# A change to a kernel

A Trainium2 kernel in Tile. Each change is traced through the code before it is run; then its result is given, and at the end why.

## The inputs

From the reference program:

~~~python
D_MODEL = 1024
BATCH = 1
SEQ = 512
DEPTH = 1
PLE_DIM = 256
EPS = 1e-6
GLA_HEADS = 4
GLA_DK = D_MODEL // 2 // GLA_HEADS
GLA_DV = D_MODEL // GLA_HEADS
GLA_RANK = 16
GLA_TAU = 16.0
GLA_CHUNK = 64
GLA_QK_W = GLA_HEADS * GLA_DK
GLA_V_W = GLA_HEADS * GLA_DV
ATT_GROUPS = ((128, 1), (512, 4), (2048, 16))
ATT_HEADS_PER_GROUP = 4
ATT_HEAD_DIM = 128
N_ATT_GROUPS = len(ATT_GROUPS)
N_ATT_HEADS = N_ATT_GROUPS * ATT_HEADS_PER_GROUP
ATT_W = ATT_HEADS_PER_GROUP * ATT_HEAD_DIM
ATT_BLOCK = 128
REL_BUCKETS = 32
REL_MAX_DIST = 2048
D_FF = 4 * D_MODEL
NEG_INF = -1e30
SPLIT_SIZES = (GLA_QK_W, GLA_QK_W, GLA_V_W, GLA_V_W, GLA_RANK,
               N_ATT_GROUPS * 3 * ATT_W, 2 * D_MODEL)
IN_COLS = sum(SPLIT_SIZES)
kernel_name = "hybrid_gla_dilated_attn_gated_block"
_drawn_inputs = setup_inputs
def setup_inputs(seed: int = 0) -> dict:
    key = jax.random.key(seed)
    ks = jax.random.split(key, 20)
    def nrm(k, shape, scale):
        return jax.random.normal(k, shape, jnp.float32) * scale
    return {
        "x": nrm(ks[0], (BATCH, SEQ, D_MODEL), 1.0),
        "p": nrm(ks[1], (DEPTH, BATCH, SEQ, PLE_DIM), 1.0),
        "ln1": 1.0 + nrm(ks[2], (DEPTH, D_MODEL), 0.02),
        "w_in": nrm(ks[3], (DEPTH, D_MODEL, IN_COLS), D_MODEL ** -0.5),
        "w_a2": nrm(ks[4], (DEPTH, GLA_RANK, GLA_QK_W), GLA_RANK ** -0.5),
        "b_a": nrm(ks[5], (DEPTH, GLA_QK_W), 0.1),
        "gla_gn": 1.0 + nrm(ks[6], (DEPTH, GLA_V_W), 0.02),
        "w_o_gla": nrm(ks[7], (DEPTH, GLA_V_W, D_MODEL), GLA_V_W ** -0.5),
        "w_o_attn": nrm(ks[8], (DEPTH, ATT_W, D_MODEL), ATT_W ** -0.5),
        "w_out": nrm(ks[9], (DEPTH, D_MODEL, D_MODEL), D_MODEL ** -0.5),
        "ln2": 1.0 + nrm(ks[10], (DEPTH, D_MODEL), 0.02),
        "w_mlp1": nrm(ks[11], (DEPTH, D_MODEL, D_FF), D_MODEL ** -0.5),
        "w_mlp2": nrm(ks[12], (DEPTH, D_FF, D_MODEL), D_FF ** -0.5),
        "ln3": 1.0 + nrm(ks[13], (DEPTH, D_MODEL), 0.02),
        "w_pp": nrm(ks[14], (DEPTH, PLE_DIM, D_MODEL), PLE_DIM ** -0.5),
        "w_pg": nrm(ks[15], (DEPTH, D_MODEL, D_MODEL), D_MODEL ** -0.5),
        "rel_bias": nrm(ks[16], (REL_BUCKETS, N_ATT_HEADS), 0.5),
        "ln_f": 1.0 + nrm(ks[17], (D_MODEL,), 0.02),
    }
def setup_inputs(seed=0):
    import zlib
    import numpy as np
    out = dict(_drawn_inputs(seed))
    spreads = {}
    factors = {'ln1': 4.029,
     'b_a': 3.896,
     'gla_gn': 8.0,
     'ln2': 12.282,
     'ln3': 200.0,
     'ln_f': 23.689,
     'rel_bias': 2.988,
     'p': 8.0,
     'w_pp': 8.0,
     'w_pg': 8.0}
    for name, (base, spread) in spreads.items():
        noise = np.random.default_rng([zlib.crc32(name.encode()), seed]).standard_normal(out[name].shape)
        drawn = base * np.exp(spread * noise) if base else spread * noise
        out[name] = __import__('jax').numpy.asarray(drawn.astype(out[name].dtype))
    for name, factor in factors.items():
        out[name] = (out[name] * factor).astype(out[name].dtype)
    return out
~~~

## The kernel

This version passes the check below. Parts that the changes do not touch are left out, as marked.

~~~python
import math
from contextlib import ExitStack
import numpy as np
import concourse.bass as bass
import concourse.tile as tile
from concourse import mybir
from concourse._compat import with_exitstack
F32 = mybir.dt.float32
F32R = mybir.dt.float32r
I32 = mybir.dt.int32
AF = mybir.ActivationFunctionType
OP = mybir.AluOpType
AX = mybir.AxisListType
PSUM = bass.MemoryType.PSUM
DRAM = bass.MemoryType.DRAM
P = 128
T = 512
D = 1024
KC = D // P
EPS = 1e-6
NEG = -1e30
HD_SCALE = 128 ** -0.5
NS = 3
GQ, GK, GV, GR, GHA, ATT, GATE = 0, 512, 1024, 2048, 3072, 3088, 7696
def att_col(g, which):
    return ATT + (g * 3 + which) * 512
QUADS = ("quad", "quadt")
def weight_units():
    u = []
    def fm(name, src, col, n, row=0):
        for j in range(n):
            u.append((f"{name}.{j}", "fm", src, row, col + j * P))
    def tm(name, src, col):
        for i in range(4):
            u.append((f"{name}.{i}", "tm", src, i * 2 * P, col))
    fm("q0", "w_in", att_col(0, 0), 4)
    u = u[NS:]
    def quad(name, src, col, kind="quad"):
        for m, k in ((0, 0), (1, 0), (1, 1), (0, 1)):
            u.append((f"{name}.A{m + 1}{k + 1}", kind, src, k, col + m * (P if kind == "quad" else 256)))
    fm("k0", "w_in", att_col(0, 1), 4)
    fm("q1", "w_in", att_col(1, 0), 4)
    fm("k1", "w_in", att_col(1, 1), 4)
    quad("q2", "w_in", att_col(2, 0))
    quad("k2", "w_in", att_col(2, 1))
    tm("v1", "w_in", att_col(1, 2))
    tm("v2", "w_in", att_col(2, 2))
    quad("v0", "w_in", att_col(0, 2), "quadt")
    quad("gq", "w_in", GQ)
    quad("gk", "w_in", GK)
    quad("gv0", "w_in", GV, "quadt")
    for j in range(4):
        u.append((f"oa.{j}", "half", "w_o_attn", 0, j * 2 * P))
    quad("r0", "w_in", GR)
    quad("r1", "w_in", GR + 512)
    quad("gv1", "w_in", GV + 512, "quadt")
    for i in range(2):
        quad(f"gb{i}", "w_in", GATE + D + i * 512)
    for i in range(2):
        quad(f"ga{i}", "w_in", GATE + i * 512)
    fm("og", "w_o_gla", 0, 8)
    fm("wo", "w_out", 0, 8)
    for q in range(8):
        quad(f"m1q{q}", "w_mlp1", q * 512)
    for sub in range(2):
        for kk in range(16):
            u.append((f"m2s{sub}.{kk}", "tm", "w_mlp2", kk * 2 * P, sub * 512))
    for j in range(2):
        u.append((f"pp{j}.0", "tm", "w_pp", 0, j * 512))
    for j in range(2):
        tm(f"pg{j}", "w_pg", j * 512)
    return u
UNITS = weight_units()
UNIT = {u[0]: i for i, u in enumerate(UNITS)}
STAGES = (("A11", "B11", "a"), ("S1", "T1", "c"), ("S2", "T2", "a"), ("A22", "T4", "d"), ("S3", "T3", "a"),
          ("A12", "B21", "b"), ("S4", "B22", "c"))
BEGIN = {0: (((0, 0), "a"),), 1: (((1, 1), "c"),), 2: (((0, 1), "a"),), 3: (((1, 0), "d"),)}
END = {4: (((1, 1), "a"), ((1, 0), "a")), 5: (((0, 0), "b"),), 6: (((0, 1), "c"),)}
def operand_order():
    names = []
    for name, kind, *_ in UNITS:
        if kind not in QUADS:
            names.append(name)
        elif name.endswith("A11"):
            names += [f"{name[:-3]}{a}" for a, _, _ in STAGES]
    return names
OPERANDS = operand_order()
OPERAND = {n: i for i, n in enumerate(OPERANDS)}
C_LN2, C_LN3, C_BA, C_GN, C_LN1, C_LO, C_N = 0, 8, 16, 20, 28, 36, 38
W0, W12 = 384, 256
NU, NW, PIECE, WAYS = 69, 5, 8, 2
NRAW = 6
NWARM = 8
@with_exitstack
def block_kernel(ctx, tc, xT, ws, pT, wts, wha, wa2, vec, lnf, rel, onehot, ident_d, mask_d, out):
    nc = tc.nc
    V, S, TE, SY, GP = nc.vector, nc.scalar, nc.tensor, nc.sync, nc.gpsimd
    const = ctx.enter_context(tc.tile_pool(name="const", bufs=1))
    wst = ctx.enter_context(tc.tile_pool(name="wst", bufs=NRAW))
    wsp = ctx.enter_context(tc.tile_pool(name="wsp", bufs=1))
    st = ctx.enter_context(tc.tile_pool(name="st", bufs=2))
    ar = ctx.enter_context(tc.tile_pool(name="ar", bufs=NU))
    mm = ctx.enter_context(tc.tile_pool(name="mm", bufs=4, space=PSUM))
    sm = ctx.enter_context(tc.tile_pool(name="sm", bufs=4, space=PSUM))
    dr = ctx.enter_context(tc.tile_pool(name="dr", bufs=1, space=DRAM))
    ctx.enter_context(tc.manual_schedule())
    def u32(name="u"):
        return ar.tile([P, T], F32, tag="u", name=name)
    def u32r(name="ur"):
        return ar.tile([P, T], F32R, tag="u", name=name)
    def mmt():
        return mm.tile([P, T], F32, tag="mm", name="mmt")
    def smt():
        return sm.tile([P, T], F32, tag="sm", name="smt")
    side, later = [], []
    def step():
        if later:
            later.pop(0)()
        if side:
            g = side.pop(0)
            if next(g, "end") != "end":
                side.insert(min(WAYS - 1, len(side)), g)
    def drain():
        while side or later:
            step()
    ready, raw = {}, {}
    done = [-3]
    def load(name):
        w = wst.tile([P, 1024], F32, tag="w", name="w")
        SY.dma_start(w, wts[UNIT[name]])
        return w
    def prepare(i):
        name = OPERANDS[i]
        if name in UNIT and UNITS[UNIT[name]][1] not in QUADS:
            raw[name] = load(name)
            return
        q, what = name.rsplit(".", 1)
        def t(x):
            return raw[f"{q}.{x}"]
        if what == "A11":
            for x in ("A11", "A21", "A22"):
                raw[f"{q}.{x}"] = load(f"{q}.{x}")
        elif what == "S1":
            w = raw[name] = wst.tile([P, 1024], F32, tag="w", name="w")
            V.tensor_tensor(w, t("A21"), t("A22"), op=OP.add)
        elif what == "S2":
            V.tensor_tensor(t("A21"), t("A11"), t("A21"), op=OP.subtract)
            raw[f"{q}.S3"] = t("A21")
            V.tensor_tensor(t("A11"), t("S1"), t("A11"), op=OP.subtract)
            raw[name] = t("A11")
        elif what == "A22":
            raw[f"{q}.A12"] = load(f"{q}.A12")
        elif what == "S4":
            V.tensor_tensor(t("S2"), t("A12"), t("S2"), op=OP.subtract)
            raw[name] = t("S2")
    def fetch(upto):
        while done[0] < min(upto, len(OPERANDS) - 1):
            i = done[0] = done[0] + 1
            if i >= 0:
                w, hi = ready[OPERANDS[i]]
                lo = wsp.tile([P, 1024], F32R, tag="lo", name="lo", bufs=NW - 1)
                V.tensor_tensor(lo, w, hi.bitcast(F32), op=OP.subtract)
                ready[OPERANDS[i]] = (hi, lo)
            if 0 <= i + 1 < len(OPERANDS):
                w = raw[OPERANDS[i + 1]]
                hi = wsp.tile([P, 1024], F32R, tag="hi", name="hi", bufs=NW)
                S.activation(hi, w, AF.Copy)
                ready[OPERANDS[i + 1]] = (w, hi)
            if 0 <= i + 2 < len(OPERANDS):
                prepare(i + 2)
    def weight(name, ahead=NW - 3):
        fetch(OPERAND[name] + ahead)
        return ready[name]
    def run(mms, n=PIECE, shared=False):
        for i in range(0, len(mms), n):
            for o, l, r, a, b in mms[i:i + n]:
                TE.matmul(o, lhsT=l, rhs=r, start=a, stop=b, skip_group_check=shared)
            step()
    def three(ps, pairs):
        res, n = [], len(pairs)
        for i, ((lh, ll), (rh, rl)) in enumerate(pairs):
            res += [(ps, lh, rh, i == 0, False), (ps, lh, rl, False, False), (ps, ll, rh, False, i == n - 1)]
        return res
    def cols(t, c):
        return t[0][:, c], t[1][:, c]
    def fm(name, rhs, off=0, w=None, ps=None):
        w = w or weight(name)
        ps = ps or mmt()
        run(three(ps, [(cols(w, slice(off + i * P, off + (i + 1) * P)), rhs[i]) for i in range(len(rhs))]))
        return ps
    def tmaj(name, lhs, evac, cls=False, tts=range(4)):
        n = len(lhs) // 2
        for i in range(n):
            weight(f"{name}.{i}", 0)
        for tt in tts:
            tok = slice(tt, T, 4) if cls else slice(tt * P, (tt + 1) * P)
            ps = mmt()
            mms = three(ps, [(cols(lhs[k], tok), cols(ready[f"{name}.{k // 2}"], slice((k % 2) * 512, (k % 2 + 1) * 512)))
                             for k in range(len(lhs))])
            if tt < 3:
                run(mms)
            else:
                for i in range(n):
                    run(mms[6 * i:6 * i + 6])
                    fetch(OPERAND[f"{name}.{n - 1}"] + i + 1 + (NW - 2 - n if n < 4 else 0))
            evac(tt, ps)
    HT = T // 2
    def halves(t):
        return slice(t * HT, (t + 1) * HT)
    def strassen(name, xo, finish, tm=False, scale=1.0, extra=None):
        bank, sums = {}, {}
        def stage(op, xname, b):
            wh, wl = weight(f"{name}.{op}")
            fresh = b not in bank
            if fresh:
                bank[b] = mmt()
            mms = []
            for pr in range(4):
                xh, xl = xo(xname, pr)
                for n in range(2):
                    o = bank[b][:, halves(n)]
                    if tm:
                        c, r = slice(n * P, (n + 1) * P), slice(pr * 256, (pr + 1) * 256)
                        three = ((xh[:, c], wh[:, r]), (xl[:, c], wh[:, r]), (xh[:, c], wl[:, r]))
                    else:
                        c = slice((2 * pr + n) * P, (2 * pr + n + 1) * P)
                        three = ((wh[:, c], xh), (wh[:, c], xl), (wl[:, c], xh))
                    for i, (l, r) in enumerate(three):
                        mms.append((o, l, r, fresh and not mms, pr == 3 and i == 2))
            run(mms, shared=True)
        def begin(c, b):
            def go():
                sums[c] = u32()
                S.activation(sums[c], bank[b], AF.Copy, scale=scale)
            later.insert(0, go)
        def end(c, b):
            later.append(lambda: finish(*c, sums[c], bank[b]))
        for i, s in enumerate(STAGES):
            stage(*s)
            for c, b in BEGIN.get(i, ()):
                begin(c, b)
            for c, b in END.get(i, ()):
                end(c, b)
            if extra:
                extra(i)
    def add(s, ps, scale=None):
        if scale is None:
            V.tensor_tensor(s, s, ps, op=OP.add)
        else:
            V.scalar_tensor_tensor(out=s, in0=ps, scalar=scale, in1=s, op0=OP.mult, op1=OP.add)
    def split_hi(x, col=None):
        hi = u32r()
        if col is None:
            S.activation(hi, x, AF.Copy)
        else:
            S.activation(hi, x, AF.Copy, scale=col)
        return hi
    def split_lo(x, hi, col=None):
        lo = u32r()
        if col is None:
            V.tensor_tensor(lo, x, hi.bitcast(F32), op=OP.subtract)
        else:
            V.scalar_tensor_tensor(out=lo, in0=x, scalar=col, in1=hi.bitcast(F32), op0=OP.mult, op1=OP.subtract)
        return hi, lo
    def split(x, col=None):
        return split_lo(x, split_hi(x, col), col)
    def split_later(x, res, j):
        def first():
            hi = split_hi(x)
            later.append(lambda: res.__setitem__(j, split_lo(x, hi)))
        later.append(first)
    def rsqrt(r, ms, n):
        v = st.tile([P, n], F32, tag=f"rv{n}", name="rv", bufs=4)
        V.tensor_scalar(v, ms, EPS, None, op0=OP.add)
        GP.tensor_tensor(r, v, mh[:, 0:n], op=OP.pow)
    def square(x):
        t = u32()
        S.activation(t, x, AF.Square, scale=1.0 / 32.0)
        return t
    def rms_tok(acc):
        ps = smt()
        for i in range(4):
            TE.matmul(ps[:, i:i + 1], lhsT=acc[:, i * P:(i + 1) * P], rhs=ones[:, 0:1], start=True, stop=True)
        r = const.tile([P, 4], F32, name="rtok", bufs=3)
        rsqrt(r, ps[:, 0:4], 4)
        return r
    def rms_gen(acc, res, wait=0, gap=0):
        for _ in range(wait):
            yield
        r = rms_tok(acc[0])
        for _ in range(gap):
# ... lines 292 to 296 left out
        for _ in range(2 + gap):
# ... lines 298 to 301 left out
        bc = const.tile([P, T], F32, tag="rstd", name="rstd", bufs=2)
        S.activation(bc, pb, AF.Copy)
        res += [r, bc, pb]
    assert D == 32 * 32
    mh = const.tile([P, 4], F32, name="mh")
    V.memset(mh, -0.5)
    warm = const.tile([P, 4], F32, name="warm")
# ... lines 309 to 317 left out
    ident = const.tile([P, P], F32, name="ident")
    SY.dma_start(ident, ident_d)
    cv = const.tile([P, C_N], F32, name="cv")
    SY.dma_start(cv, vec)
    whs = const.tile([P, KC, 32], F32, name="whs")
    SY.dma_start(whs, wha)
    ones = const.tile([P, P], F32, name="ones")
    GP.memset(ones, 1.0)
    ones_r = const.tile([P, P], F32R, name="ones_r")
    S.activation(ones_r, ones, AF.Copy)
    pw = smt()
    for _ in range(NWARM):
        TE.matmul(pw[:, 0:P], lhsT=ones, rhs=ones, start=True, stop=True)
    rst = u32()
    GP.memset(rst, 1.0)
    GP.memset(rst[:, ::64], 0.0)
    xsr = []
    acc, sq = None, None
    q0ps = [mmt() for _ in range(NS)]
    for k in range(KC):
        x, ln = xr[k], wr[k][:, NS * P:NS * P + 1]
        hi, lo = u32r(), u32r()
        c = slice(0, NS * P)
        S.activation(hi[:, c], wr[k][:, c], AF.Copy)
        xh = split_hi(x, ln)
        V.tensor_tensor(lo[:, c], wr[k][:, c], hi[:, c].bitcast(F32), op=OP.subtract)
        xsr.append(split_lo(x, xh, ln))
        if k == 1:
            acc = sq
        elif k > 1:
            V.tensor_tensor(acc, acc, sq, op=OP.add)
        sq = square(x)
        xh, xl = xsr[k]
        for i in range(NS):
# ... lines 352 to 354 left out
            TE.matmul(q0ps[i], lhsT=lo[:, c], rhs=xh, start=False, stop=k == KC - 1)
    V.tensor_tensor(acc, acc, sq, op=OP.add)
    for k in range(KC):
        V.tensor_scalar(whs[:, k, :], whs[:, k, :], wr[k][:, NS * P:NS * P + 1], None, op0=OP.mult)
    fetch(0)
    norm1, low, zin = [], [], []
    mask = const.tile([P, P], I32, name="mask")
    WB = W0 + 2 * W12
    bias0, bias12 = [], []
    xn, xs, tx = [], [None] * KC, {}
    def renorm():
        for j in range(KC + 1):
            if j < KC:
                t = u32()
                V.scalar_tensor_tensor(out=t, in0=xr[j], scalar=cv[:, C_LN1 + j:C_LN1 + j + 1], in1=norm1[1],
                                       op0=OP.mult, op1=OP.mult)
                xn.append((t, split_hi(t)))
            if j:
                xs[j - 1] = split_lo(*xn[j - 1])
            yield
    def xsums():
        for g in range(2):
            t1, t2, t3, t4 = (u32() for _ in range(4))
            for p in range(2):
                x0, x1 = (xn[4 * g + 2 * p + k][0] for k in range(2))
                o = halves(p)
                V.tensor_tensor(t1[:, o], x0[:, halves(1)], x0[:, halves(0)], op=OP.subtract)
                V.tensor_tensor(t2[:, o], x1[:, halves(1)], t1[:, o], op=OP.subtract)
                yield
                V.tensor_tensor(t3[:, o], x1[:, halves(1)], x0[:, halves(1)], op=OP.subtract)
                V.tensor_tensor(t4[:, o], x1[:, halves(0)], t2[:, o], op=OP.subtract)
                yield
            names, ts, hi = ("T1", "T2", "T3", "T4"), (t1, t2, t3, t4), [split_hi(t1)]
            for i in range(4):
                if i < 3:
                    hi.append(split_hi(ts[i + 1]))
                tx[names[i], g] = split_lo(ts[i], hi[i])
                yield
    def xs_op(name, pr):
        if name in ("B11", "B21", "B22"):
            return cols(xs[2 * pr + int(name[1]) - 1], halves(int(name[2]) - 1))
        return cols(tx[name, pr // 2], halves(pr % 2))
    def setup():
        yield from rms_gen([acc], norm1)
        side.append(renorm())
        GP.dma_start(mask, mask_d)
        wa = u32()
        GP.dma_start(wa, wa2)
        ra = u32()
        V.memset(ra[0:33, 0:12], NEG)
        GP.dma_start(ra[0:32, 0:12], rel)
        ohs = []
        for o, w in ((0, W0), (W0, 2 * W12)):
            oh = u32()
            GP.dma_start(oh[0:33, 0:w], onehot[:, o:o + w])
            ohs.append(oh)
        yield
# ... lines 412 to 416 left out
        V.tensor_tensor(ha, pha, norm1[1], op=OP.mult)
        yield
        wb = u32r()
        wah = split_hi(wa)
        V.tensor_scalar(wa, wa, cv[:, C_LO:C_LO + 1], None, op0=OP.mult)
        V.scalar_tensor_tensor(out=wb, in0=wah.bitcast(F32), scalar=cv[:, C_LO + 1:C_LO + 2], in1=wa,
                               op0=OP.mult, op1=OP.add)
        zin.extend([wb, split(ha)])
        yield
        yield
        yield from decay()
        c_dram = dr.tile([4, WB], F32, name="c_dram")
        for g, (o, w) in enumerate(((0, W0), (W0, W12), (W0 + W12, W12))):
            pc = smt()
            oh = ohs[0] if g == 0 else ohs[1][:, (g - 1) * W12:g * W12]
            TE.matmul(pc[0:4, 0:w], lhsT=ra[0:33, 4 * g:4 * g + 4], rhs=oh[0:33, 0:w], start=True, stop=True)
            cs = u32()
            V.tensor_copy(cs[0:4, 0:w], pc[0:4, 0:w])
            GP.dma_start(c_dram[:, o:o + w], cs[0:4, 0:w])
            yield
        cb_dram = dr.tile([4, P, WB], F32, name="cb_dram")
        for h in range(4):
            GP.dma_start(cb_dram[h], c_dram[h:h + 1, :].to_broadcast([P, WB]))
        yield
        for h in range(4):
            base = cb_dram[h]
            def band(o, w):
                return bass.AP(tensor=base.tensor, offset=base.offset + o + 127, ap=[[WB - 1, P], [1, w]])
            bt = u32()
            bias0.append(bt[:, 0:256])
            bias12.append(bt[:, 256:512])
            GP.dma_start(bt[:, 0:256], band(0, 256))
            for g in (0, 1):
                GP.dma_start(bt[:, 256 + g * P:256 + (g + 1) * P], band(W0 + g * W12, P))
        yield
    def cm(ap):
        return ap.rearrange("p (m c) -> p c m", c=4)
    def c3(ap):
        return ap.rearrange("p (c m) -> p c m", c=4)
    def qk0_evac(ps, scale):
        o = u32()
        V.scalar_tensor_tensor(out=o, in0=ps, scalar=scale, in1=norm1[1], op0=OP.mult, op1=OP.mult)
        return o
    def qk_cls(name, scale):
        res = []
        for j in range(4):
            o, ps = u32(), fm(f"{name}.{j}", xs)
            S.activation(c3(o), cm(ps), AF.Copy, scale=scale)
            res.append(o)
        return res
    def heads(name, scale, cls=False):
        res = [u32() for _ in range(4)]
        def finish(m, t, s, ps):
            for n in range(2):
                o, a, b = res[2 * n + m], s[:, halves(n)], ps[:, halves(n)]
                if cls:
                    o, a, b = c3(o)[:, :, t * 64:(t + 1) * 64], cm(a), cm(b)
                else:
                    o = o[:, halves(t)]
                if scale == 1.0:
                    V.tensor_tensor(o, a, b, op=OP.add)
                else:
                    V.scalar_tensor_tensor(out=o, in0=b, scalar=scale, in1=a, op0=OP.mult, op1=OP.add)
        strassen(name, xs_op, finish, scale=scale)
        return res
    def values(name, parts=False):
        res = {}
        def finish(m, t, s, ps):
            add(s, ps)
            res[m, t] = s
            if parts:
                split_later(s, res, (m, t))
        strassen(name, xs_op, finish, tm=True)
        return res
    def vproj(name):
        res = []
        def evac(tt, ps):
            o = u32()
            S.activation(o, ps, AF.Copy)
            res.append(o)
        tmaj(name, xs, evac, True)
        return res
    def softmax(ps, n0, bias, nm, sums, col, prob):
        p3 = ps.rearrange("p (a k) -> p a k", a=2)
        q3 = prob.rearrange("p (a k) -> p a k", a=2)
        if n0:
            for a, s in ((0, n0), (1, 0)):
                V.tensor_tensor(q3[:, a, s:], p3[:, a, s:], bias[:, s:], op=OP.add)
                V.tensor_reduce(nm[:, col + a:col + a + 1], q3[:, a, s:], axis=AX.X, op=OP.max, negate=True)
        else:
            V.tensor_tensor(q3, p3, bias[:, None, :].to_broadcast([P, 2, 256]), op=OP.add)
            V.tensor_reduce(nm[:, col:col + 2], q3, axis=AX.X, op=OP.max, negate=True)
        def exps():
            for a, s in ((0, n0), (1, 0)):
                S.activation(q3[:, a, s:], q3[:, a, s:], AF.Exp, bias=nm[:, col + a:col + a + 1],
                             accum_out=sums[:, col + a:col + a + 1])
        later.append(exps)
    st12 = const.tile([P, 2, 16], F32, name="st12")
    st0 = const.tile([P, 2, 16], F32, name="st0")
    sn = const.tile([P, 2, 16], F32, name="sn")
    p12, p0 = [], []
    def scores12():
        for h in range(4):
            for cp in range(2):
                ps = smt()
                for a in range(2):
                    c = slice((2 * cp + a) * P, (2 * cp + a + 1) * P)
                    TE.matmul(ps[:, a * 256:a * 256 + P], lhsT=q1[h][:, c], rhs=k1[h][:, c], start=True, stop=True)
                    TE.matmul(ps[:, a * 256 + P:a * 256 + 256], lhsT=q2[h][:, c], rhs=k2[h][:, c],
                              start=True, stop=True)
                yield
                pr = u32()
                softmax(ps, 0, bias12[h], st12[:, 0, :], st12[:, 1, :], h * 4 + cp * 2, pr)
                p12.append(pr)
        yield
        yield
        s_dram = dr.tile([8, T], F32, name="s_dram")
        GP.dma_start(s_dram.rearrange("r (m c) -> m r c", c=4), st12.rearrange("p s (h c) -> p (s h) c", c=4))
        s_row = u32()
        GP.dma_start(s_row[0:32, 0:P], s_dram.rearrange("r (b t) -> (r b) t", b=4))
        for _ in range(6):
            yield
        pst = smt()
        TE.transpose(pst[:, 0:32], s_row[0:32, 0:P], ident[0:32, 0:32])
        yield
        V.tensor_copy(sn.rearrange("p a b -> p (a b)"), pst[:, 0:32])
    def scores0():
        for h in range(4):
            for bp in range(2):
                ps = smt()
                for a in range(2):
                    b = 2 * bp + a
                    lo = 0 if b else P
                    TE.matmul(ps[:, a * 256 + lo:a * 256 + 256], lhsT=q0[h][:, b * P:(b + 1) * P],
                              rhs=k0[h][:, (b - 1) * P + lo:(b + 1) * P], start=True, stop=True)
                yield
                pr = u32()
                softmax(ps, P if bp == 0 else 0, bias0[h], st0[:, 0, :], st0[:, 1, :], h * 4 + bp * 2, pr)
                p0.append(pr)
    cn0 = const.tile([P, 16], F32, name="cn0")
    cc = const.tile([P, 4, 4], F32, name="cc")
    def weights():
        def small(name):
            return st.tile([P, 16], F32, tag=name, name=name, bufs=1)
        nmx, e0, e1, e2, dn, cn1 = (small(n) for n in ("nmx", "e0", "e1", "e2", "dn", "cn1"))
        V.tensor_tensor(nmx, st0[:, 0, :], sn[:, 0, :], op=OP.min)
        V.tensor_tensor(e0, nmx, st0[:, 0, :], op=OP.subtract)
        V.tensor_tensor(e1, nmx, sn[:, 0, :], op=OP.subtract)
        S.activation(e0, e0, AF.Exp)
        S.activation(e1, e1, AF.Exp)
# ... lines 567 to 569 left out
        V.tensor_tensor(dn, e1, sn[:, 1, :], op=OP.mult)
        V.tensor_tensor(dn, dn, e2, op=OP.add)
        V.reciprocal(dn, dn)
        V.tensor_tensor(cn0, e0, dn, op=OP.mult)
        V.tensor_tensor(cn1, e1, dn, op=OP.mult)
# ... lines 575 to 580 left out
        k_dram = dr.tile([4, T], F32, name="k_dram")
        GP.dma_start(k_dram.rearrange("h (b t) -> (h b) t", b=4), ct[0:16, 0:P])
        GP.dma_start(cc, k_dram.rearrange("h (m c) -> m h c", c=4))
        for _ in range(4):
            yield
    oa = [None] * 4
    def v0_tile(b, h):
        c = b % 2 * 256 + h % 2 * P
        return v0[h // 2, b // 2][:, c:c + P]
    def pv(h):
        hs = slice(h * P, (h + 1) * P)
        def scaled(pr, col, lo):
            for a in range(2):
                V.tensor_scalar(pr[:, a * 256 + lo[a]:a * 256 + 256], pr[:, a * 256 + lo[a]:a * 256 + 256],
                                col[a], None, op0=OP.mult)
# ... lines 596 to 631 left out
        V.tensor_tensor(cm(u0), c3(pu), cm(u0), op=OP.add)
        split_later(u0, oa, h)
    gb_ = []
    def decay():
        for h in range(4):
            pz = smt()
            c = slice(h * P, (h + 1) * P)
            for i, r in enumerate(zin[1]):
                TE.matmul(pz, lhsT=zin[0][:, c], rhs=r, start=i == 0, stop=i == 1)
            yield
            ba = cv[:, C_BA + h:C_BA + h + 1]
            t, la, b = u32(), u32(), u32()
            S.activation(t, pz, AF.Abs, bias=ba)
            V.tensor_scalar(la, pz, ba, 0.0, op0=OP.add, op1=OP.min)
            def logs(t=t):
                S.activation(t, t, AF.Exp, scale=-1.0)
                S.activation(t, t, AF.Ln, bias=1.0)
            def scan(t=t, la=la, b=b):
                V.tensor_tensor(la, la, t, op=OP.subtract)
                V.tensor_tensor_scan(b, rst, la, 0.0, op0=OP.mult, op1=OP.add)
            later.extend([logs, scan])
            gb_.append(b)
    def v8(ap):
        return ap.rearrange("p (n c) -> p n c", c=64)
    og, ons_ = [None] * KC, [None] * 4
    def mm3(o, l, lc, r, start, stop):
        for i, (a, b) in enumerate(((0, 0), (0, 1), (1, 0))):
            TE.matmul(o, lhsT=l[a][:, lc], rhs=r[b], start=start and i == 0, stop=stop and i == 2)
    def gla(h):
# ... lines 661 to 664 left out
        S.activation(e, b, AF.Exp, scale=1.0 / 16.0)
# ... lines 666 to 670 left out
        dec = st.tile([P, 8], F32, tag=f"dec{h}", name="dec", bufs=1)
        dab = st.tile([P, 4], F32, tag=f"dab{h}", name="dab", bufs=1)
        V.tensor_copy(dec, e[:, 63::64])
        V.tensor_tensor(q, q, e, op=OP.mult)
# ... lines 675 to 681 left out
        V.tensor_tensor(kx, k, ex, op=OP.mult)
        V.tensor_tensor(k, k, ea, op=OP.mult)
# ... lines 684 to 726 left out
        V.scalar_tensor_tensor(out=s[2], in0=s[1], scalar=dab[:, 1:2], in1=pu[:, 256:512], op0=OP.mult, op1=OP.add)
# ... lines 728 to 730 left out
        V.scalar_tensor_tensor(out=s[3], in0=s[2], scalar=dab[:, 2:3], in1=pu[:, 0:256], op0=OP.mult, op1=OP.add)
# ... lines 732 to 738 left out
        for half in range(2):
            sq.append(st.tile([P, 2], F32, tag="gsq", name="gsq", bufs=4))
            r.append(st.tile([P, 2], F32, tag="grs", name="grs", bufs=4))
            on.append(u32())
        def outs(half):
            po.append(smt())
            for a in range(2):
                p = 2 * half + a
                c = slice(p * P, (p + 1) * P)
                o = po[half][:, a * 256:(a + 1) * 256]
                mm3(o, atr, c, vh[p], True, p == 0)
                if p:
                    mm3(o, qps, c, (ss[p][:, 0:256], ss[p][:, 256:512]), False, True)
        def sums(half):
            for a in range(2):
                c = slice(a * 256, (a + 1) * 256)
                S.activation(on[half][:, c], po[half][:, c], AF.Square, scale=1.0 / 16.0,
                             accum_out=sq[half][:, a:a + 1])
        def scaled(half):
            for a in range(2):
                c = slice(a * 256, (a + 1) * 256)
                S.activation(on[half][:, c], po[half][:, c], AF.Copy, scale=r[half][:, a:a + 1])
        outs(0)
        yield
        sums(0)
        outs(1)
        yield
        rsqrt(r[0], sq[0], 2)
        sums(1)
        yield
        scaled(0)
# ... lines 770 to 773 left out
    def gla_out(h):
        for f in range(2):
            j = 2 * h + f
            pts = smt()
            for p in range(4):
                TE.transpose(pts[:, p * P:(p + 1) * P],
                             ons_[h][p // 2][:, (p % 2) * 256 + f * P:(p % 2) * 256 + (f + 1) * P], ident)
            yield
            V.scalar_tensor_tensor(out=rg[j], in0=pts, scalar=cv[:, C_GN + j:C_GN + j + 1], in1=rg[j],
                                   op0=OP.mult, op1=OP.mult)
            split_later(rg[j], og, j)
    side.append(setup())
    q0t = fm("q0.3", xsr, ps=smt())
    q0 = [qk0_evac(p, HD_SCALE) for p in q0ps + [q0t]]
    k0 = [qk0_evac(fm(f"k0.{j}", xsr), 1.0) for j in range(4)]
    drain()
    side.append(scores0())
    side.append(xsums())
    q1 = qk_cls("q1", HD_SCALE)
    k1 = qk_cls("k1", 1.0)
    drain()
    q2 = heads("q2", HD_SCALE, True)
    k2 = heads("k2", 1.0, True)
    drain()
    side.append(scores12())
    v1 = vproj("v1")
    v2 = vproj("v2")
    drain()
    side.append(weights())
    v0 = values("v0")
    drain()
    side.extend(pv(h) for h in range(4))
    gq = heads("gq", HD_SCALE)
    gk = heads("gk", 1.0)
    gv = [values("gv0", True)]
    drain()
    side.extend(gla(h) for h in range(2))
    y_dram = dr.tile([KC, P, T], F32, name="y_dram")
    for j in range(KC):
        y = u32()
        S.activation(y, fm(None, oa, (j % 2) * 512, weight(f"oa.{j // 2}")), AF.Copy)
        GP.dma_start(y_dram[j], y)
    rg, tb, ga = [], [], []
    def gates(name, i, res, make):
        new = [u32() for _ in range(4)]
        res.extend(new)
        def finish(m, t, s, ps):
            add(s, ps)
            later.append(lambda: make([4 * i + 2 * n + m for n in range(2)], [new[2 * n + m][:, halves(t)] for n in range(2)], s, t))
        strassen(f"{name}{i}", xs_op, finish)
    def silu(js, outs, s, t):
        g = u32()
        S.activation(g, s, AF.Sigmoid)
        def mult():
            for n in range(2):
                V.tensor_tensor(outs[n], s[:, halves(n)], g[:, halves(n)], op=OP.mult)
        later.append(mult)
    def sigmoid(js, outs, s, t):
        for n in range(2):
            S.activation(outs[n], s[:, halves(n)], AF.Sigmoid)
    for i in range(2):
        gates("r", i, rg, silu)
    gv.append(values("gv1", True))
    while later:
        later.pop(0)()
    side.extend(gla(h) for h in range(2, 4))
    side.extend(gla_out(h) for h in range(4))
    for i in range(2):
        gates("gb", i, tb, sigmoid)
    def merge(j):
        y = u32()
        GP.dma_start(y, y_dram[j])
        def mult():
            V.tensor_tensor(tb[j], tb[j], y, op=OP.mult)
        return mult
    while later:
        later.pop(0)()
    later.extend(merge(j) for j in range(KC))
    for i in range(2):
        gates("ga", i, ga, sigmoid)
    drain()
    mix = [None] * KC
    for j in range(KC):
        py = fm(f"og.{j}", og)
        V.tensor_tensor(ga[j], py, ga[j], op=OP.mult)
        V.tensor_tensor(tb[j], tb[j], ga[j], op=OP.add)
        if j < KC - 1:
            split_later(tb[j], mix, j)
        else:
            mix[j] = split(tb[j])
    drain()
    xx = []
    for j in range(KC):
        t = u32()
        GP.dma_start(t, xT[j * P:(j + 1) * P, :])
        xx.append(t)
    def normed(j, col, res, acc):
        x, c = xx[j], cv[:, col + j:col + j + 1]
        def first():
            hi, sq = split_hi(x, c), square(x)
            def second():
                res[j] = split_lo(x, hi, c)
                if j:
                    V.tensor_tensor(acc[0], acc[0], sq, op=OP.add)
                else:
                    acc.append(sq)
            later.append(second)
        later.append(first)
    acc1, norm2 = [], []
    blk, xop = [None, None], {}
    def operand(name, g, x):
        xop[name, g] = split(x)
    def x1_tile(j):
        x, c = xx[j], cv[:, C_LN2 + j:C_LN2 + j + 1]
        g, p, k = j // 4, j % 4 // 2, j % 2
        def first():
            if blk[g] is None:
                blk[g] = [[u32(), u32()], [u32(), u32()]]
            for t in range(2):
                V.tensor_scalar(blk[g][k][t][:, halves(p)], x[:, halves(t)], c, None, op0=OP.mult)
            sq = square(x)
            if j:
                V.tensor_tensor(acc1[0], acc1[0], sq, op=OP.add)
            else:
                acc1.append(sq)
        def left():
            (b11, b12), _ = blk[g]
            operand("B11", g, b11)
            t1 = u32()
            V.tensor_tensor(t1, b12, b11, op=OP.subtract)
            operand("T1", g, t1)
            blk[g].append(t1)
        names, srcs, his = ("T2", "T4", "T3", "B21", "B22"), [], []
        def sums():
            (_, b12), (b21, b22), t1 = blk[g]
            t2, t3, t4 = u32(), u32(), u32()
            V.tensor_tensor(t2, b22, t1, op=OP.subtract)
            his.append(split_hi(t2))
            V.tensor_tensor(t4, b21, t2, op=OP.subtract)
            V.tensor_tensor(t3, b22, b12, op=OP.subtract)
            srcs.extend((t2, t4, t3, b21, b22))
        def splits(i):
            def go():
                if i < 4:
                    his.append(split_hi(srcs[i + 1]))
                xop[names[i], g] = split_lo(srcs[i], his[i])
            return go
        return [first] + {2: [left], 3: [sums] + [splits(i) for i in range(5)]}.get(j % 4, [])
    for j in range(KC):
        ps = fm(f"wo.{j}", mix)
        V.tensor_tensor(xx[j], xx[j], ps, op=OP.add)
        later.extend(x1_tile(j))
    while len(later) > 5:
        step()
    side.append(rms_gen(acc1, norm2, 6, 2))
    hid = [None] * 32
    def x1_op(name, pr):
        return cols(xop[name, pr // 2], halves(pr % 2))
    def quad(q):
        def finish(m, t, s, ps):
            add(s, ps)
            def scale():
                o = s.rearrange("p (n t) -> p n t", n=2)
                V.scalar_tensor_tensor(out=o, in0=o, scalar=0.0,
                                       in1=norm2[1][:, None, halves(t)].to_broadcast([P, 2, HT]),
                                       op0=OP.max, op1=OP.mult)
            def act():
                for n in range(2):
                    j = 4 * q + 2 * n + m
                    if hid[j] is None:
                        hid[j] = u32()
                    S.activation(hid[j][:, halves(t)], s[:, halves(n)], AF.Square)
            later.extend([scale, act])
        def extra(i):
            if i in (3, 4):
                later.append(lambda: hid_split(i - 3))
        strassen(f"m1q{q}", x1_op, finish, extra=extra if q == 7 else None)
    hs = {}
    def hid_split(k):
        if k < 32:
            hs[k] = split(hid[k])
    for q in range(8):
        quad(q)
        if q == 0 and not norm2:
            drain()
    for k in (2, 3):
# ... lines 960 to 963 left out
    for sub in range(2):
        pss = [mmt() if sub == 0 else smt() for _ in range(4)]
        for kk in range(16):
            wh, wl = weight(f"m2s{sub}.{kk}")
# ... lines 968 to 975 left out
            for k in (2 * kk + 4, 2 * kk + 5):
                hid_split(k if k < 32 or sub else k - 32)
            if sub == 1 and kk == 8:
                for k in range(2):
                    t = u32()
                    GP.dma_start(t, pT[k * P:(k + 1) * P, :])
                    pt.append(split(t))
                for g in range(2):
                    t = u32()
                    GP.dma_start(t, lnf[:, g * 512:(g + 1) * 512].to_broadcast([P, 512]))
                    lnb.append(t)
        for o in range(4):
            j = 4 * sub + o
            V.tensor_tensor(xx[j], xx[j], pss[o], op=OP.add)
            normed(j, C_LN3, x2s, acc2)
    while later:
        step()
    pps = []
    def evac_pp(tt, ps):
        t = u32()
        S.activation(t, ps, AF.Copy)
        pps.append(t)
# ... lines 998 to 1015 left out
    ss2 = const.tile([P, 12], F32, name="ss2")
    sp2 = const.tile([P, 4], F32, name="sp2")
    fr = const.tile([P, 4], F32, name="fr")
    def gated(ps, i, c, tt, col):
        n = c.stop - c.start
        sg = u32()
        S.activation(sg[:, 0:n], ps[:, 0:n], AF.Sigmoid, scale=rt3[0][:, tt:tt + 1])
        V.tensor_tensor(sg[:, 0:n], sg[:, 0:n], pps[i][:, c], op=OP.mult)
        V.tensor_tensor(x2t[i][:, c], x2t[i][:, c], sg[:, 0:n], op=OP.add)
        S.activation(sg[:, 0:n], x2t[i][:, c], AF.Square, scale=1.0 / 32.0, accum_out=ss2[:, col:col + 1])
    def evac_pg0(tt, ps):
        if len(x2t) < 8:
            drain()
        gated(ps, tt, slice(0, 512), tt, tt)
        V.tensor_scalar(sp2[:, tt:tt + 1], ss2[:, tt:tt + 1], EPS, None, op0=OP.add)
        V.tensor_tensor(x2t[tt], x2t[tt], lnb[0], op=OP.mult)
    def scale_out(tt, col):
        V.tensor_scalar(sp2[:, tt:tt + 1], ss2[:, col:col + 1], sp2[:, tt:tt + 1], None, op0=OP.add)
        GP.tensor_tensor(fr[:, tt:tt + 1], sp2[:, tt:tt + 1], mh[:, 0:1], op=OP.pow)
        o = u32()
        S.activation(o, x2t[tt], AF.Copy, scale=fr[:, tt:tt + 1])
        S.dma_start(out[tt * P:(tt + 1) * P, 0:512], o)
    def put(tt, c):
        n = c.stop - c.start
        o = u32()
        V.scalar_tensor_tensor(out=o[:, 0:n], in0=x2t[4 + tt][:, c], scalar=fr[:, tt:tt + 1], in1=lnb[1][:, c],
                               op0=OP.mult, op1=OP.mult)
        SY.dma_start(out[tt * P:(tt + 1) * P, 512 + c.start:512 + c.stop], o[:, 0:n])
    def evac_pg1(tt, ps):
        gated(ps, 4 + tt, slice(0, 512), tt, 4 + tt)
        scale_out(tt, 4 + tt)
        put(tt, slice(0, 512))
# ... lines 1048 to 1052 left out
        ps = mmt()
# ... lines 1054 to 1061 left out
def _bucket(n):
    max_exact = 16
    nf = np.maximum(n, 1).astype(np.float32)
    large = max_exact + (np.log(nf / max_exact) / np.log(2048 / max_exact) * 16).astype(np.int32)
    large = np.minimum(large, 31)
    return np.where(n < max_exact, n, large).astype(np.int32)
def _onehot():
    o = np.zeros((33, W0 + 2 * W12), np.float32)
    j = np.arange(W0)
    d = 255 - j
    row = np.where((d >= 0) & (d <= 128), _bucket(np.maximum(d, 0)), 32)
    o[row, j] = 1.0
    j = np.arange(W12)
    d = 127 - j
    b4 = _bucket(np.maximum(d, 0) * 4)
    o[np.where(d >= 0, b4, 32), W0 + j] = 1.0
    o[np.where((d >= 0) & (d % 4 == 0), b4, 32), W0 + W12 + j] = 1.0
    return o
def _layout(inputs):
    f = {k: np.asarray(v) for k, v in inputs.items()}
    src = {k: f[k][0] for k in ("w_in", "w_o_gla", "w_o_attn", "w_out", "w_mlp1", "w_mlp2", "w_pp", "w_pg")}
    wts = np.empty((len(UNITS), P, 1024), np.float32)
    for i, (_, kind, s, r, c) in enumerate(UNITS):
# ... lines 1085 to 1096 left out
        wts[i] = a.reshape(P, 1024)
# ... lines 1098 to 1100 left out
    wa2 = np.tile(f["w_a2"][0], (8, 1))
    vec = np.concatenate([v.reshape(-1, P).T for v in (f["ln2"][0], f["ln3"][0],
                                                       f["b_a"][0], f["gla_gn"][0], f["ln1"][0])]
                         + [np.tile(np.repeat(np.float32([[0, 1], [1, -1]]), 16, axis=0), (4, 1))], axis=1)
# ... lines 1105 to 1121 left out
def kernel(**inputs):
# ... lines 1123 to 1126 left out
    for name, a in _layout(inputs).items():
        arrays[f"in_{name}_dram"] = a
        args.append(nc.dram_tensor(f"in_{name}_dram", a.shape, mybir.dt.from_np(a.dtype), kind="ExternalInput").ap())
    args.append(nc.dram_tensor("out_0_dram", (T, D), F32, kind="ExternalOutput").ap())
# ... lines 1131 to 1135 left out
~~~

## The check

Each version is built for the chip and then run in the instruction-level simulator with its race detector on. The run must end, and the outputs must be finite and agree with the reference within bounds. A version can fail by a data race, a semaphore race, a deadlock, NaN or inf, wrong values, a read of memory that it has not written, or a refusal by the build. The simulator fills memory that was never written with NaN and refuses most reads of bytes that still belong to an earlier tile. Tile gives a tile its slot at its first write; tiles of one tag take their slots in the order in which the code first writes them, while other ready work may be reordered; a deadlock over slots is found when the kernel is built.

## Change 1, to the kernel above

~~~diff
--- before.py
+++ after.py
@@ -72,10 +72,11 @@
     return u
 UNITS = weight_units()
 UNIT = {u[0]: i for i, u in enumerate(UNITS)}
-STAGES = (("A11", "B11", "a"), ("S1", "T1", "c"), ("S2", "T2", "a"), ("A22", "T4", "d"), ("S3", "T3", "a"),
-          ("A12", "B21", "b"), ("S4", "B22", "c"))
-BEGIN = {0: (((0, 0), "a"),), 1: (((1, 1), "c"),), 2: (((0, 1), "a"),), 3: (((1, 0), "d"),)}
-END = {4: (((1, 1), "a"), ((1, 0), "a")), 5: (((0, 0), "b"),), 6: (((0, 1), "c"),)}
+STAGES = (("A11", "B11", "a"), ("S1", "T1", "c"), ("A22", "T4", "d"), ("S2", "T2", "a"), ("A12", "B21", "b"),
+          ("S4", "B22", "c"), ("S3", "T3", "a"))
+BEGIN = {0: (((0, 0), "a"),), 1: (((1, 1), "c"),), 2: (((1, 0), "d"),), 3: (((0, 1), "a"),)}
+END = {4: (((0, 0), "b"),), 5: (((0, 1), "c"),), 6: (((1, 1), "a"), ((1, 0), "a"))}
+LEAD = 5
 def operand_order():
     names = []
     for name, kind, *_ in UNITS:
@@ -86,6 +87,7 @@
     return names
 OPERANDS = operand_order()
 OPERAND = {n: i for i, n in enumerate(OPERANDS)}
+EARLY = {max(i - LEAD, 0): n[:-4] for n, i in OPERAND.items() if n.endswith(".A11")}
 C_LN2, C_LN3, C_BA, C_GN, C_LN1, C_LO, C_N = 0, 8, 16, 20, 28, 36, 38
 W0, W12 = 384, 256
 NU, NW, PIECE, WAYS = 69, 5, 8, 2
@@ -124,35 +126,29 @@
         while side or later:
             step()
     ready, raw = {}, {}
-    done = [-3]
+    done = [-4]
     def load(name):
         w = wst.tile([P, 1024], F32, tag="w", name="w")
         SY.dma_start(w, wts[UNIT[name]])
         return w
     def prepare(i):
         name = OPERANDS[i]
-        if name in UNIT and UNITS[UNIT[name]][1] not in QUADS:
+        if i in EARLY:
+            q = EARLY[i]
+            w = raw[f"{q}.S1"] = load(f"{q}.A21")
+            GP.dma_start(w, wts[UNIT[f"{q}.A22"]], accum_op=OP.add)
+        if name in UNIT:
             raw[name] = load(name)
-            return
-        q, what = name.rsplit(".", 1)
-        def t(x):
-            return raw[f"{q}.{x}"]
-        if what == "A11":
-            for x in ("A11", "A21", "A22"):
-                raw[f"{q}.{x}"] = load(f"{q}.{x}")
-        elif what == "S1":
-            w = raw[name] = wst.tile([P, 1024], F32, tag="w", name="w")
-            V.tensor_tensor(w, t("A21"), t("A22"), op=OP.add)
-        elif what == "S2":
-            V.tensor_tensor(t("A21"), t("A11"), t("A21"), op=OP.subtract)
-            raw[f"{q}.S3"] = t("A21")
-            V.tensor_tensor(t("A11"), t("S1"), t("A11"), op=OP.subtract)
-            raw[name] = t("A11")
-        elif what == "A22":
-            raw[f"{q}.A12"] = load(f"{q}.A12")
+    def sums(i):
+        q, _, what = OPERANDS[i].rpartition(".")
+        if what == "S2":
+            w = raw[f"{q}.S2"] = raw[f"{q}.S1"]
+            V.tensor_tensor(w, w, raw[f"{q}.A11"], op=OP.add)
+            w = raw[f"{q}.S3"] = raw[f"{q}.A11"]
+            GP.dma_start(w, wts[UNIT[f"{q}.A21"]], accum_op=OP.add)
         elif what == "S4":
-            V.tensor_tensor(t("S2"), t("A12"), t("S2"), op=OP.subtract)
-            raw[name] = t("S2")
+            w = raw[f"{q}.S4"] = raw[f"{q}.S2"]
+            V.tensor_tensor(w, w, raw[f"{q}.A12"], op=OP.add)
     def fetch(upto):
         while done[0] < min(upto, len(OPERANDS) - 1):
             i = done[0] = done[0] + 1
@@ -167,7 +163,9 @@
                 S.activation(hi, w, AF.Copy)
                 ready[OPERANDS[i + 1]] = (w, hi)
             if 0 <= i + 2 < len(OPERANDS):
-                prepare(i + 2)
+                sums(i + 2)
+            if 0 <= i + 3 < len(OPERANDS):
+                prepare(i + 3)
     def weight(name, ahead=NW - 3):
         fetch(OPERAND[name] + ahead)
         return ready[name]
@@ -231,7 +229,7 @@
         def begin(c, b):
             def go():
                 sums[c] = u32()
-                S.activation(sums[c], bank[b], AF.Copy, scale=scale)
+                S.activation(sums[c], bank[b], AF.Copy, scale=-scale if c[0] else scale)
             later.insert(0, go)
         def end(c, b):
             later.append(lambda: finish(*c, sums[c], bank[b]))
@@ -243,11 +241,11 @@
                 end(c, b)
             if extra:
                 extra(i)
-    def add(s, ps, scale=None):
-        if scale is None:
-            V.tensor_tensor(s, s, ps, op=OP.add)
+    def add(m, out, s, ps, scale=1.0):
+        if scale == 1.0:
+            V.tensor_tensor(out, s, ps, op=OP.subtract if m else OP.add)
         else:
-            V.scalar_tensor_tensor(out=s, in0=ps, scalar=scale, in1=s, op0=OP.mult, op1=OP.add)
+            V.scalar_tensor_tensor(out=out, in0=ps, scalar=-scale if m else scale, in1=s, op0=OP.mult, op1=OP.add)
     def split_hi(x, col=None):
         hi = u32r()
         if col is None:
@@ -372,17 +370,19 @@
             if j:
                 xs[j - 1] = split_lo(*xn[j - 1])
             yield
+    def minus(o, a, b):
+        V.scalar_tensor_tensor(out=o, in0=a, scalar=-1.0, in1=b, op0=OP.mult, op1=OP.subtract)
     def xsums():
         for g in range(2):
             t1, t2, t3, t4 = (u32() for _ in range(4))
             for p in range(2):
                 x0, x1 = (xn[4 * g + 2 * p + k][0] for k in range(2))
                 o = halves(p)
-                V.tensor_tensor(t1[:, o], x0[:, halves(1)], x0[:, halves(0)], op=OP.subtract)
-                V.tensor_tensor(t2[:, o], x1[:, halves(1)], t1[:, o], op=OP.subtract)
+                V.tensor_tensor(t1[:, o], x0[:, halves(0)], x0[:, halves(1)], op=OP.subtract)
+                minus(t2[:, o], t1[:, o], x1[:, halves(1)])
                 yield
                 V.tensor_tensor(t3[:, o], x1[:, halves(1)], x0[:, halves(1)], op=OP.subtract)
-                V.tensor_tensor(t4[:, o], x1[:, halves(0)], t2[:, o], op=OP.subtract)
+                minus(t4[:, o], t2[:, o], x1[:, halves(0)])
                 yield
             names, ts, hi = ("T1", "T2", "T3", "T4"), (t1, t2, t3, t4), [split_hi(t1)]
             for i in range(4):
@@ -423,8 +423,6 @@
                                op0=OP.mult, op1=OP.add)
         zin.extend([wb, split(ha)])
         yield
-        yield
-        yield from decay()
         c_dram = dr.tile([4, WB], F32, name="c_dram")
         for g, (o, w) in enumerate(((0, W0), (W0, W12), (W0 + W12, W12))):
             pc = smt()
@@ -473,16 +471,13 @@
                     o, a, b = c3(o)[:, :, t * 64:(t + 1) * 64], cm(a), cm(b)
                 else:
                     o = o[:, halves(t)]
-                if scale == 1.0:
-                    V.tensor_tensor(o, a, b, op=OP.add)
-                else:
-                    V.scalar_tensor_tensor(out=o, in0=b, scalar=scale, in1=a, op0=OP.mult, op1=OP.add)
+                add(m, o, a, b, scale)
         strassen(name, xs_op, finish, scale=scale)
         return res
     def values(name, parts=False):
         res = {}
         def finish(m, t, s, ps):
-            add(s, ps)
+            add(m, s, s, ps)
             res[m, t] = s
             if parts:
                 split_later(s, res, (m, t))
@@ -796,6 +791,7 @@
     k2 = heads("k2", 1.0, True)
     drain()
     side.append(scores12())
+    side.append(decay())
     v1 = vproj("v1")
     v2 = vproj("v2")
     drain()
@@ -812,13 +808,13 @@
     for j in range(KC):
         y = u32()
         S.activation(y, fm(None, oa, (j % 2) * 512, weight(f"oa.{j // 2}")), AF.Copy)
-        GP.dma_start(y_dram[j], y)
+        S.dma_start(y_dram[j], y)
     rg, tb, ga = [], [], []
     def gates(name, i, res, make):
         new = [u32() for _ in range(4)]
         res.extend(new)
         def finish(m, t, s, ps):
-            add(s, ps)
+            add(m, s, s, ps)
             later.append(lambda: make([4 * i + 2 * n + m for n in range(2)], [new[2 * n + m][:, halves(t)] for n in range(2)], s, t))
         strassen(f"{name}{i}", xs_op, finish)
     def silu(js, outs, s, t):
@@ -900,18 +896,18 @@
             (b11, b12), _ = blk[g]
             operand("B11", g, b11)
             t1 = u32()
-            V.tensor_tensor(t1, b12, b11, op=OP.subtract)
+            V.tensor_tensor(t1, b11, b12, op=OP.subtract)
             operand("T1", g, t1)
             blk[g].append(t1)
-        names, srcs, his = ("T2", "T4", "T3", "B21", "B22"), [], []
+        names, srcs, his = ("T4", "T2", "B21", "B22", "T3"), [], []
         def sums():
             (_, b12), (b21, b22), t1 = blk[g]
             t2, t3, t4 = u32(), u32(), u32()
-            V.tensor_tensor(t2, b22, t1, op=OP.subtract)
-            his.append(split_hi(t2))
-            V.tensor_tensor(t4, b21, t2, op=OP.subtract)
+            minus(t2, t1, b22)
+            minus(t4, t2, b21)
+            his.append(split_hi(t4))
             V.tensor_tensor(t3, b22, b12, op=OP.subtract)
-            srcs.extend((t2, t4, t3, b21, b22))
+            srcs.extend((t4, t2, b21, b22, t3))
         def splits(i):
             def go():
                 if i < 4:
@@ -931,7 +927,7 @@
         return cols(xop[name, pr // 2], halves(pr % 2))
     def quad(q):
         def finish(m, t, s, ps):
-            add(s, ps)
+            add(m, s, s, ps)
             def scale():
                 o = s.rearrange("p (n t) -> p n t", n=2)
                 V.scalar_tensor_tensor(out=o, in0=o, scalar=0.0,
~~~

### Trace

1. The diff, in order.
   - `STAGES`, `BEGIN`, `END`: stage order and the banks a, c, d, b.
   - `LEAD`, `EARLY`: the index at which an S1 buffer is started.
   - `done = [-4]`, `prepare`, new `sums`, `fetch`: tag "w", 6 slots, two accumulating DMAs per quad.
   - `begin`, `add`: signs of row m=1.
   - `minus`, `xsums`: signs of T1, T2, T4.
   - `setup`/`decay`: `decay` moves beside `scores12`.
   - `heads`, `values`, `gates`, `quad`: the new `add` signature.
   - y store: issued from `S`.
   - `x1_tile`: signs, and the order T4, T2, B21, B22, T3.

2. Algebra. Does the product survive when `_layout` (partly left out) has no diff hunk? The old S1=A21+A22, S2=S1-A11, S3=A11-A21, S4=A12-S2 give the product of the stored blocks. The new S2=S1+A11, S3=A11+A21, S4=S2+A12. Substitute a21=-A21 and a22=-A22. Then S1 is minus the Winograd S1 of a, S2 is minus its S2, and S3=A11-a21 and S4=A12-S2(a) match.
   - T1=B11-B12 is negated. `minus` yields -a-b, so T2=-T1-B22 is the negated old T2, and T4=-T2-B21 is the negated old T4. T3 is unchanged.
   - Signs cancel in S1·T1 and S2·T2. A22·T4 equals a22 times the old T4. The banks hold row 0 correctly and row 1 as minus the stored row.
   - Row 1 is flipped back: `scale=-scale if c[0]`, then `s - ps`, or `ps * -scale + s`. For scale 1.0 that is -d-a; for HD_SCALE it is -HD_SCALE·(d+a). Unchanged weights fit.

3. Stage bookkeeping. Is every bank captured at the right moment?
   - a after stage 0 is A11·B11, read for (0,0).
   - c after 1 is S1·T1, read for (1,1).
   - d after 2 is A22·T4, read for (1,0).
   - a after 3 is U2, read for (0,1).
   - b ends (0,0) at 4; c with S4·B22 added ends (0,1) at 5; a with S3·T3 added ends both (1,·) at 6.

   `begin` does `later.insert(0, go)`, so it is emitted at the first `step` of the following stage, which writes another bank: stage 1 is c, 2 is d, 3 is a, 4 is b. The c read is emitted in stage 2, before stage 5 writes c. Only a fresh bank's first matmul has start, clearing the 2 KiB bank's bits once; the second half overwrites where bits are clear, and later stages accumulate, as the Trainium skill's PSUM page describes. Stage values hold.

4. PSUM slots. At a stage's 24 matmuls there are three steps. In `quad`, stage 5 pops finish00, scale, act; stage 6 pops finish01, scale, act. When the next product opens its a, only the old a is pending, against 4 slots. Its two finishes are popped in the new stage 0. They need only old TensorE work, so the engines form no cycle. After `quad(7)` the `m2s` loop wants four banks; the seam's lines 960-963 are left out. Old a's readers still depend on nothing issued later by TensorE.

5. Fetch indices. `fetch(0)` from -4: i=-3 prepares 0; -2 prepares 1; -1 makes hi 0 and prepares 2; 0 makes lo 0, hi 1, prepares 3. All raw entries exist first. q2.A11 has index 13, so EARLY has key 8: q2's S1 buffer starts there. `"q2.A11"[:-4]` is "q2". The last quad is m1q7; the `m2s` and later names are in `UNIT` and load plainly.

6. Buffers reused in place, with A11 at index n. Can a sum overwrite a raw operand before its low part is taken?
   - At i=n+1: lo of S1, hi of A22, then S2 = S1 + A11 into S1's buffer. lo of A11 was at i=n. The S3 accumulation into A11's buffer follows that V read.
   - At i=n+3: lo of S2 first, then S4 = S2 + A12. A12 was prepared at i=n+1.
   - S3's hi is at i=n+5, its lo at n+6.

   Each old reader precedes its overwrite in the code, so dependency tracking orders it.

7. "w" slots. S lives i=n-8..n+5, A11 n-3..n+6, A22 n-1..n+2, A12 n+1..n+4; the next quad's S starts at n-1, its A11 at n+4. At i=n+1 the live ones are S, A11, A22, A12, next S: 5. At n+4: S, A11, next S, next A11: 4. Coming from fm weights, i=n-4 has three plain tiles and S: 4. Six suffice, with every slot's last reader emitted before reuse.

8. Accumulating DMA. Is it legal, and ordered? The Trainium skill's DMA page ties accumulate to GpSimd issue and warns that a write landing between the accumulate's read and write is lost. Both are `GP.dma_start`, F32 to F32, 1024 elements per row, each destination named once. The first follows the `SY` load of the same tile, the second follows V and S readers of A11; these are tile dependencies with completion waits. The hi activation later reads the tile, hence waits on it. Closed for both.

9. Moved `decay`. Are `zin` and `gb_` ready? `setup` is drained long before; `drain()` after v2 finishes the scans before `gla`. Slots of "u" entering `scores12`: xs 16, tx 16, p0 8, q/k 16, bt 4, zin 3, rst 1 = 64. The two generators alternate.
   - Step 3: pr0 makes 65, then head 0's q/k free to 61; v1[0] 62.
   - Step 4: t, la, b: 65.
   - Step 5: pr1 66, bt0 freed 65.
   - Step 6: scan frees 2, new three: 66; v1[1] 67.
   - Step 7: pr2 68, then 64.
   - Step 8: 67, then zin freed, 64.
   - Step 10: about 66.

   The peak 68 fits 69. `smt` holds one pz and one ps between yields, of 4.

10. Lifetimes of `sums` in `strassen`: still four at most, but two rather than one cross into the next product. In q6 of the MLP: xx 8, xop 28, hid 24, sums 4, new hid 2 less one freed: about 65. During the gate phases `gla` is partly left out, so that total cannot be formed.

11. `x1_tile`: `len(later) > 5` leaves the five `splits`. Stage 0 pops T4, T2, B21; stage 2 asks T4, stage 3 T2. `his[0]` is T4's hi and `srcs[0]` is t4; later indices match. `minus` has SBUF F32 operands and legal ALU ops.

12. Remaining. `S.dma_start(y_dram[j], y)` is a plain HWDGE copy; `merge` reads the same DRAM tile, so the read depends on it. `sums` at kernel level is shadowed only inside `strassen`, `softmax`, `gla` and `x1_tile`, so `fetch` finds the right one. All printed `add` calls use the new arguments.

13. Weighing. No printed line gives a fault. The riskiest new access is the accumulation of A21 into A11's buffer; the preceding `V.tensor_tensor(w, w, raw[f"{q}.A11"], op=OP.add)` and the earlier lo of A11 are emitted first on the same tile. The residual risk is "u" occupancy in the gate phases beside `gla`. The expectation is that the version passes.

Verdict before the run: it passes the check (chance of passing: 82 in 100).

### Result

The version read memory that it had not written, or went out of bounds.

~~~text
RuntimeError: Attempt to read data for sbuf tensor st12_323 (id: 78) accessed memory that's partially uninitialized
~~~

## Trying a fix

The message names `st12`; 323 and 78 are its identifiers. Its second row holds the `accum_out` sums of `exps`, which `softmax` puts on `later`. The change appends `decay()` beside `scores12()`, and decay adds four pairs `logs, scan` to that queue, while `step` pops one entry. Counting steps, pops start at 4, softmax 7 is traced at 14, and the store of `st12` to `s_dram` at 16, after 13 pops of 16 entries. The `exps` of softmax 5, 6 and 7 are still queued, so columns 10 to 15 of the sums are unwritten. Two fixed `yield` lines sufficed only when scores12 ran alone. The repair must hold the store until the queue is empty; waiting there keeps `decay` where the change moved it. No other printed store depends on such a count.

~~~diff
--- before.py
+++ after.py
@@ -524,6 +524,6 @@
                 softmax(ps, 0, bias12[h], st12[:, 0, :], st12[:, 1, :], h * 4 + cp * 2, pr)
                 p12.append(pr)
-        yield
-        yield
+        while later:
+            yield
         s_dram = dr.tile([8, T], F32, name="s_dram")
         GP.dma_start(s_dram.rearrange("r (m c) -> m r c", c=4), st12.rearrange("p s (h c) -> p (s h) c", c=4))
~~~

Nothing printed refills `later` once `decay` ends at step 10, so the queue empties at step 19 and the store then follows all eight `exps`. The loop ends, since every step pops before it advances a generator. `s_row` takes its slot three steps later, when the query and key tiles are free, so 69 slots should hold. What remains is a fault further on in the gate or MLP products, which this run may not have reached. Chance of passing: 86 in 100.

The patched version passed the check.

The run confirms that the store came too early; the patched version was not run on a chip. The patch cures this: `exps` 7 is last in the queue, so waiting for it to empty adds no further order. It gives up only three steps' earlier issue of that store. "Nothing printed refills `later` once `decay` ends at step 10" is false: softmax 4 to 7 append at steps 11 to 14; step 19 still holds.

## Why change 1 failed

A deferred writer counts only once its closure has run: dependencies follow the order in which the code emits instructions, so a read emitted before a queued write does not wait for it. `step()` pops one `later` entry per step. Alone, `scores12` adds at most one per step, so the two bare `yield`s covered the last `exps`. By the code a chip would be harmed (not run): stale sums reach `sn` and `dn`.

The trace in hindsight. Step 9 went wrong. It asked only "Are `zin` and `gb_` ready?" and counted "u" slots and `smt` tiles. It noted "The two generators alternate" and even followed the scans out of `later`, yet never followed the `exps` entries to their consumer. That the two bare `yield`s before `s_dram` still covered the queue was assumed without checking.

The printed code was enough: one pop per step, against three appends per two steps while both generators are active. The queue holds 5 entries after step 10, still 5 after step 14, and 3 when the DMA is emitted at step 16. The `v1` and `v2` projections add no entries that alter this.

Step 13's "No printed line gives a fault" is therefore false, and its choice of the accumulating DMA as riskiest access looked in the wrong place. Its remark on "u" occupancy concerned space, not this order. Two queue counts in other steps are also too broad, though neither caused the failure. Step 4's pops do not hold for `quad(7)`, where `extra` queues `hid_split(1)` behind finish00, so stage 5 pops finish00, `hid_split(1)` and scale. Step 10's "two rather than one" holds for `heads` but not for the MLP `quad`: there the old order also left two finishes, (0,0) and (0,1), for the next product. The patched version passed with the accumulating DMAs unchanged.

To carry over. When a change adds entries to a shared queue of deferred writes, or alters how often it is popped or how its generators take turns, count the appends and pops up to each consumer, and confirm that the last deferred writer is emitted before the read.
